# A change to a kernel

A Trainium2 kernel in raw Bass. Each change is traced through the code before it is run; then its result is given, and at the end why.

## The inputs

From the reference program:

~~~python
D_MODEL = 1024
BATCH = 1
SEQ = 256
DEPTH = 2
CHUNK = 64
Q_BLOCK = 128
N_MIXERS = 3
EPS = 1e-6
RET_HEADS = 4
RET_DK = D_MODEL
RET_DV = 2 * D_MODEL
RET_HK = RET_DK // RET_HEADS
RET_HV = RET_DV // RET_HEADS
RET_IN = 2 * RET_DK + 2 * RET_DV
ROPE_BASE = 10000.0
FOX_HEADS = 16
FOX_HD = 64
FOX_W = FOX_HEADS * FOX_HD
FOX_IN = 4 * FOX_W + FOX_HEADS
FOX_FORGET_BIAS = 2.0
GLA_HEADS = 4
GLA_DK = D_MODEL // 2
GLA_DV = D_MODEL
GLA_HK = GLA_DK // GLA_HEADS
GLA_HV = GLA_DV // GLA_HEADS
GLA_RANK = 16
GLA_TAU = 16.0
GLA_IN = 2 * GLA_DK + 2 * GLA_DV + GLA_RANK
MAX_POS_OFFSET = 100000
DEEPNORM_ALPHA = (2.0 * DEPTH) ** 0.25
DEEPNORM_BETA = (8.0 * DEPTH) ** -0.25
LN_EPS = 1e-5
NEG_INF = -1e30
CONV_KERNEL = 31
SHORT_KERNEL = 3
NSA_HEADS = 16
NSA_KV_HEADS = 4
NSA_GROUP = NSA_HEADS // NSA_KV_HEADS
HEAD_DIM = D_MODEL // NSA_HEADS
CMP_BLOCK = 32
CMP_STRIDE = 16
SLC_BLOCK = 64
SLC_TOP_N = 16
SLC_FORCED_LOCAL = 2
FORCE_BONUS = 1e4
WINDOW = 512
NSA_QBLK = 64
def setup_inputs(seed=0):
    out = dict(first_inputs(seed))
    for name, value in second_inputs(seed + 1).items():
        if name != "x":
            out[name + "_2"] = value
    return out
def setup_inputs(seed=0):
    import zlib
    import numpy as np
    out = dict(_drawn_inputs(seed))
    spreads = {}
    factors = {'norm_g': 3.479,
     'fox_b_f': 3.172,
     'fox_q_gain': 8.0,
     'fox_k_gain': 8.0,
     'final_g': 48.484,
     'conf_b_dw_2': 36.952,
     'conf_ln_g_2': 93.876,
     'conf_ln_b_2': 109.505}
    for name, (base, spread) in spreads.items():
        noise = np.random.default_rng([zlib.crc32(name.encode()), seed]).standard_normal(out[name].shape)
        drawn = base * np.exp(spread * noise) if base else spread * noise
        out[name] = __import__('jax').numpy.asarray(drawn.astype(out[name].dtype))
    for name, factor in factors.items():
        out[name] = (out[name] * factor).astype(out[name].dtype)
    return out
~~~

## The kernel

This version passes the check below. Parts that the changes do not touch are left out, as marked.

~~~python
from contextlib import ExitStack
import numpy as np
import concourse.bass as bass
from concourse import mybir
F32 = mybir.dt.float32
I32 = mybir.dt.int32
ACT = mybir.ActivationFunctionType
ALU = mybir.AluOpType
AX = mybir.AxisListType
P = 128
D = 1024
KB = D // P
T = 256
NT = T // P
CHUNK = 64
RH, RHK, RHV = 4, 256, 512
RV = RH * RHV
FH, FD = 16, 64
# ... lines 19 to 29 left out
RMS_EPS = 1e-6
LN_EPS = 1e-5
ALPHA = float((2.0 * 2) ** 0.25)
BIG = 1e30
RING = 3
UNITS = 4
MOD_BUFS = 5
COLS = 512
ROWS = 4
# ... lines 39 to 46 left out
V_C, V_NORM, V_CB, V_CG, V_CBETA, V_SC = 0, 1, 3, 4, 5, 6
V_DW = V_SC + STAPS
NVEC = V_DW + TAPS
REGION = 15360
C_IDENT, C_TRI, C_ONES = 0, 128, 256
# ... lines 52 to 65 left out
    half = RHK // 2
# ... lines 67 to 89 left out
PLAN = weight_plan()
CHUNK_AT = {key: n for n, key in enumerate(PLAN)}
PRE = len(PLAN)
# ... lines 93 to 99 stand in the diff
    g += [("mod_cols", 1, "D")] + [("ret_s", h, "D") for h in range(2)]
    g += [("ret_g", i, "A") for i in range(4, 6)] + [("ret_s", h, "D") for h in range(2, RH)]
    g += [("ret_o", i, "D") for i in range(4)]
    g += [("ret_g", i, "A") for i in range(6, 8)]
    g += [("ret_o", i, "D") for i in range(4, 8)]
    g += [("ret_uT", i, "S") for i in range(8)]
# ... lines 106 to 113 stand in the diff
    for i in range(FH + 3):
        if i < FH:
            g += [("fox_s", i, "D")]
        if 2 <= i < FH + 2:
            g += [("fox_pT", i - 2, "A")]
# ... lines 119 to 142 left out
BANKS = bank_plan()
BANK_AT = {(name, i): n for n, (name, i, _) in enumerate(BANKS)}
NBANK = 8
EMPTIER = {"A": "A", "D": "D", "S": "D"}
def emptied_by(n):
    who = EMPTIER[BANKS[n][2]]
    return who, sum(EMPTIER[b[2]] == who for b in BANKS[:n + 1])
# ... lines 150 to 160 left out
PRE_UNITS_COUNTED = sum(unit_counted(u) for u in range(2 * PRE))
def unit_bank(u):
    name, i = PLAN[u // 2]
# ... lines 164 to 171 stand in the diff
def build(nc, t, out):
    ctx = ExitStack()
    with ctx:
        def sb(name, shape, dt=F32):
            return ctx.enter_context(nc.sbuf_tensor(name, shape, dt))
        def sem(name):
            return ctx.enter_context(nc.semaphore(name))
        ring = sb("ring", [P, RING, ROWS * D])
        F32R = mybir.dt.float32r
        units_at = nc.sbuf_base
        units = sb("units", [P, UNITS, 2, ROWS * D // 2], F32R)
        mod_first = nc.alloc_sbuf_tensor_at("mod_first", [P, MOD_BUFS, 3 * D], F32, offset=units_at)
# ... lines 184 to 190 stand in the diff
        fence = sb("fence", [P, REGION])
        const = sb("const", [P, C_END])
        vec = sb("vec", [P, KB, NVEC])
        c_act = sb("c_act", [P, KB])
        in_scale = sb("in_scale", [P, KB])
        in_shift = sb("in_shift", [P, KB])
# ... lines 197 to 203 stand in the diff
        cum = sb("cum", [P, NT, FH])
        mx = sb("mx", [P, 2, 2])
        rsum = sb("rsum", [P, 2, 2])
        rinv = sb("rinv", [P, 2, 2])
        sumsq = sb("sumsq", [P, NT])
# ... lines 209 to 220 left out
        def region(at, *shape):
            n = int(np.prod(shape))
            v = R[:, at:at + n]
            if len(shape) == 2:
                return v.rearrange("p (a b) -> p a b", a=shape[0])
            if len(shape) == 3:
                return v.rearrange("p (a b c) -> p a b c", a=shape[0], b=shape[1])
            return v
        ident = const[:, C_IDENT:C_IDENT + P]
# ... lines 230 to 235 left out
        xn = region(0, NT, D)
# ... lines 237 to 245 left out
        acc = region(12288, 3 * D)
        decay = region(12288, RH, T)
        dec_p = region(13312, 2, 3 * P)
        half_rows = region(3072, 2, 512)
# ... lines 250 to 260 stand in the diff
        prob = region(13056, 2, 384)
        probT = region(13824, 4, 384)
        u_pad = region(0, KB, TAPS - 1 + T)
# ... lines 264 to 270 left out
        final_row = region(14336, D)
# ... lines 272 to 283 left out
        e_acc = region(7168, NT, D)
# ... lines 285 to 289 left out
        out_g = gate[:, :]
        out_b = region(13312, D)
# ... lines 292 to 297 left out
        acc_seeded = sem("acc_seeded")
# ... lines 299 to 301 left out
        small_loaded = sem("small_loaded")
        bf_loaded = sem("bf_loaded")
# ... lines 304 to 310 left out
        affine_low = sem("affine_low")
# ... lines 312 to 317 left out
        emptied = {"A": sem("bank_emptied_by_scalar"), "D": sem("bank_emptied_by_vector")}
        c_ready = sem("c_ready")
        acc_clear = sem("acc_clear")
        sumsq_ready = sem("sumsq_ready")
        root_asked = sem("root_asked")
        root_ready = sem("root_ready")
        xn_ready = sem("xn_ready")
# ... lines 325 to 330 left out
        logf_in = sem("logf_in")
# ... lines 332 to 353 left out
        gate_emptied = sem("gate_emptied")
        up_emptied = sem("up_emptied")
# ... lines 356 to 359 left out
        vector_step = sem("vector_step")
# ... lines 361 to 396 left out
        def unit_parts(n, half):
            size = ROWS * D // 2
            src = ring[:, n % RING, half * size:(half + 1) * size]
            dst = [units[:, (2 * n + half) % UNITS, i, :] for i in range(2)]
# ... lines 401 to 428 left out
        def sweeps(eng, body, before=None):
# ... lines 430 to 443 left out
        def _(sp):
# ... lines 445 to 460 left out
            for n in range(PRE):
                if n >= RING:
                    sp.wait_ge(unit_ready, 2 * (n - RING) + 2)
                dst, src = pre_load(n)
# ... lines 465 to 468 left out
            def expert(e, q, more, number):
                for j in range(PER_EXPERT):
                    sp.wait_ge(unit_ready, e * (2 * PER_EXPERT) + 2 * (PRE + j - RING) + 2)
                    if j < 2 * PAIRS:
                        w = t["moe_w_gate_2"] if j % 2 == 0 else t["moe_w_up_2"]
                        src = w[0].rearrange("e (k p) n -> e p k n", p=P)[
                            bass.ds(e - number * NE, 1), :, :, (j // 2) * COLS:(j // 2 + 1) * COLS]
                        dst = as_cols(ring[:, (PRE + j) % RING], KB)
                    else:
                        r = (j - 2 * PAIRS) * ROWS
                        src = t["moe_w_down_2"][0].rearrange("e (r p) n -> e p r n", p=P)[
                            bass.ds(e - number * NE, 1), :, r:r + ROWS, :]
                        dst = as_rows(ring[:, (PRE + j) % RING], ROWS)
                    sp.dma_start(dst, src.rearrange("o p k n -> (o p) k n")).then_inc(slot_filled[(PRE + j) % RING], 16)
# ... lines 483 to 488 left out
        def _(pe):
            mm = nc.tensor.matmul
            def take_bank(name, i):
                n = BANK_AT[name, i]
                if n >= NBANK:
                    who, count = emptied_by(n - NBANK)
                    pe.wait_ge(emptied[who], count)
                return psum[:, n % NBANK, :]
            def wait_emptied(name, i):
                who, count = emptied_by(BANK_AT[name, i])
                pe.wait_ge(emptied[who], count)
# ... lines 500 to 506 left out
            def transpose_in(name, src, ready=None):
                banks = [take_bank(name, g) for g in range(4)]
                for tt in range(NT):
                    if ready is not None:
                        ready(tt)
                    for g in range(4):
                        for j in range(2):
                            last = nc.tensor.transpose(banks[g][:, j * T + tt * P:j * T + (tt + 1) * P],
# ... lines 515 to 521 stand in the diff
                    w = unit(n, half, lambda a: as_cols(a, 4))
# ... lines 523 to 528 stand in the diff
                            last.then_inc(bank_filled, 1)
                    if half == 0:
                        last.then_inc(weights_used, 1)
            def feature_chunk(name, i, ready=None):
# ... lines 533 to 580 left out
            def modulation_columns(i):
# ... lines 582 to 586 left out
                for m in range(2 * KB):
                    last = mm(b[:, m:m + 1], acc[:, m * P:(m + 1) * P], ones[:, 0:1], start=True, stop=True)
                last.then_inc(bank_filled, 1)
            def modulation_gate(i):
                for half in range(2):
# ... lines 592 to 599 stand in the diff
                    feature_chunk(name, c, (lambda g: pe.wait_ge(affine_low, g + 1)) if (name, c) == ("ret_q", 0) else None)
            for c in range(4):
                token_chunk("ret_v", c)
# ... lines 603 to 609 left out
            def ret_read(h):
# ... lines 611 to 613 left out
                mm(b, p[:, 0:P], rv[:, 0, cols_h], start=True, stop=True).then_inc(bank_filled, 1)
                b = take_bank("ret_o", 2 * h + 1)
                mm(b, p[:, P:2 * P], rv[:, 0, cols_h], start=True, stop=False)
                mm(b, p[:, 2 * P:3 * P], rv[:, 1, cols_h], start=False, stop=True).then_inc(bank_filled, 1)
# ... lines 618 to 620 left out
            wait_emptied("ret_k", RH - 1)
# ... lines 622 to 632 left out
            for h in range(RH):
                pe.wait_ge(ret_u_ready, 2 * (h + 1))
                for g in range(2 * h, 2 * h + 2):
                    b = take_bank("ret_uT", g)
                    for j in range(2):
                        for tt in range(NT):
                            last = nc.tensor.transpose(b[:, j * T + tt * P:j * T + (tt + 1) * P],
                                                       rg[:, tt, (2 * g + j) * P:(2 * g + j + 1) * P], ident)
                    last.then_inc(bank_filled, 1)
# ... lines 642 to 648 stand in the diff
                for k in range(KB):
                    f = b[:, 2 * tt * FH:2 * (tt + 1) * FH]
# ... lines 651 to 659 stand in the diff
                feature_chunk("fox_g", c)
            pe.wait_ge(logf_ready, 1)
            b = take_bank("fox_cum", 0)
            mm(b[:, 0:FH], tri, logf[:, 0, :], start=True, stop=True)
            mm(b[:, FH:2 * FH], ones, logf[:, 0, :], start=True, stop=False)
            mm(b[:, FH:2 * FH], tri, logf[:, 1, :], start=False, stop=True)
            mm(b[0:FH, P:2 * P], logf[:, 0, :], tri, start=True, stop=True)
            mm(b[0:FH, 2 * P:3 * P], logf[:, 0, :], ones, start=True, stop=False)
            mm(b[0:FH, 2 * P:3 * P], logf[:, 1, :], tri, start=False, stop=True).then_inc(bank_filled, 1)
            wait_emptied("fox_q", 3)
            transpose_in("fox_qT", fq_tok)
            wait_emptied("fox_k", 3)
# ... lines 672 to 681 stand in the diff
            def fox_turn(h):
                b = take_bank("fox_pT", h)
                pe.wait_ge(probs_ready, h + 1)
                for j in range(3):
                    last = nc.tensor.transpose(b[:, j * P:(j + 1) * P], prob[:, h % 2, j * P:(j + 1) * P], ident)
# ... lines 687 to 696 left out
            for i in range(FH + 3):
                if i < FH:
                    if i % 4 == 0:
                        wait_emptied("fox_qT", i // 4)
# ... lines 701 to 768 left out
            def wide_product(e, q, j):
# ... lines 770 to 773 left out
                for half in range(2):
                    w = expert_unit(e, q, j, half, lambda a: as_cols(a, 4))
                    for k in range(4):
                        kk = 4 * half + k
# ... lines 778 to 833 left out
        def _(act):
            act.dma_start(x[:, :, :], t["x"][0].rearrange("(t p) d -> p t d", p=P)).then_inc(x_loaded, 16)
            act.dma_start(pos_i, t["positions"][0:1, :].to_broadcast([P, T])).then_inc(pos_loaded, 16)
            act.dma_start(wf[:, :, :], cols(w_fox, 4 * D, FH)).then_inc(small_loaded, 16)
            act.dma_start(w_router[:, :, :], cols(t["moe_w_router_2"][0], 0, NE)).then_inc(small_loaded, 16)
            for j in range(2):
                act.dma_start(gains[j * FD:(j + 1) * FD, 0:1], t["fox_q_gain"].rearrange("a d -> d a")
                              ).then_inc(small_loaded, 16)
                act.dma_start(gains[j * FD:(j + 1) * FD, 1:2], t["fox_k_gain"].rearrange("a d -> d a")
                              ).then_inc(small_loaded, 16)
            def bank(name, i):
                n = BANK_AT[name, i]
                act.wait_ge(bank_filled, n + 1)
                return psum[:, n % NBANK, :]
            def pairs(b):
                return b.rearrange("p (j n) -> p j n", j=2)
            def wait_emptied(name, i):
                who, count = emptied_by(BANK_AT[name, i])
                act.wait_ge(emptied[who], count)
            split = [0]
            def highs_until(n):
                for m in range(split[0], n + 1):
                    act.wait_ge(slot_filled[m % RING], 16 * (m // RING + 1))
                    parts = used_units(m)
                    for half, narrow in parts:
                        if 2 * m + half >= UNITS:
                            act.wait_ge(*released(2 * m + half - UNITS))
                        src, dst = unit_parts(m, half)
                        if narrow:
                            src, dst = narrow(src), [narrow(d) for d in dst]
                        nc.scalar.copy(dst[0], src).then_inc(unit_high, 3 - len(parts))
                split[0] = max(split[0], n + 1)
            def square_rows(junk, ready=None):
# ... lines 867 to 875 stand in the diff
                    n = 4 * i + g
                    if n >= 2:
                        act.wait_ge(affine_low, n - 1)
                    for j in range(2):
                        k = 2 * g + j
                        last = nc.scalar.activation(affine_t[:, 2 * (g % 2) + j, :], b[:, j, :], ACT.Identity,
                                                    scale=in_scale[:, k:k + 1], bias=in_shift[:, k:k + 1])
                    last.then_inc(emptied["A"], 1)
            def high_in(name, dst, n=4):
                for g in range(n):
                    nc.scalar.copy(dst[:, 2 * g:2 * g + 2, :], pairs(bank(name, g))).then_inc(bank_high, 1)
            act.wait_ge(x_loaded, 16)
            square_rows(xn)
            wait_emptied("vecs", 0)
            nc.scalar.activation(c_act[:, :], vec[:, :, V_C], ACT.Silu).then_inc(c_ready, 1)
            act.wait_ge(small_loaded, 6 * 16)
            nc.scalar.copy(wf_r[:, :, 0:FH], wf[:, :, :]).then_inc(wf_ready, 1)
# ... lines 893 to 897 left out
            wait_emptied("mod_cols", 0)
# ... lines 899 to 903 left out
            wait_emptied("ret_k", RH - 1)
            for c in range(4):
                for tt in range(NT):
                    nc.scalar.copy(rv[:, tt, c * 512:(c + 1) * 512], bank("ret_v", 2 * c + tt)
                                   ).then_inc(emptied["A"], 1)
                highs_until(CHUNK_AT["ret_v", c] + 2)
            act.wait_ge(mod_used, 2 * KB)
            for c in range(4):
# ... lines 912 to 914 left out
                if c == 1:
                    act.wait_ge(bank_filled, BANK_AT["mod_cols", 1] + 1)
                    act.dma_start(decay, t["decay"].rearrange("p (h n) -> p h n", h=RH)).then_inc(decay_loaded, 16)
# ... lines 918 to 920 left out
            square_rows(xn1, lambda tt: wait_emptied("ret_y", 2 * tt + 1))
            affine(1)
            highs_until(CHUNK_AT["ret_out", 3] + 2)
            for s, name in enumerate(("fox_q", "fox_k")):
                for c in range(2):
                    for tt in range(NT):
# ... lines 927 to 931 left out
                        nc.scalar.activation(fsq[:, n % 2, :], b, ACT.Square).then_inc(fox_sq, 1)
                    highs_until(CHUNK_AT[name, c] + 2)
                if s == 0:
                    act.wait_ge(logf_in, 1)
                    nc.scalar.activation(logf_t[:, 1, :], logf_t[:, 1, :], ACT.Exp).then_inc(scalar_step, 1)
                    act.wait_ge(scalar_step, 1)
                    nc.scalar.activation(logf_t[:, 1, :], logf_t[:, 1, :], ACT.Ln, bias=1.0).then_inc(logf_mid, 1)
            for c in range(2):
                for tt in range(NT):
                    nc.scalar.copy(fv[:, tt, c * 512:(c + 1) * 512], bank("fox_v", 2 * c + tt)
                                   ).then_inc(emptied["A"], 1)
                highs_until(CHUNK_AT["fox_v", c] + 2)
            for c in range(2):
                for g in range(2 * c, 2 * c + 2):
                    nc.scalar.activation(fgT[:, 2 * g:2 * g + 2, :], pairs(bank("fox_g", g)), ACT.Silu
                                         ).then_inc(emptied["A"], 1)
# ... lines 948 to 955 stand in the diff
                    if i >= 2:
                        act.wait_ge(bank_filled, BANK_AT["fox_pT", i - 2] + 1)
                    nc.scalar.activation(prob[:, i % 2, 0:P], logits[:, i % 2, 0:P], ACT.Exp,
                                         bias=mx[:, i % 2, 0:1], accum_out=rsum[:, i % 2, 0:1])
                    nc.scalar.activation(prob[:, i % 2, P:3 * P], logits[:, i % 2, P:3 * P], ACT.Exp,
                                         bias=mx[:, i % 2, 1:2], accum_out=rsum[:, i % 2, 1:2]).then_inc(probs_exp, 1)
                if i >= 2:
                    h = i - 2
                    if h >= 4:
                        act.wait_ge(bank_filled, BANK_AT["fox_o", (h - 4) // 2] + 1)
                    nc.scalar.copy(probT[:, h % 4, :], bank("fox_pT", h)[:, 0:3 * P]).then_inc(emptied["A"], 1)
            highs_until(CHUNK_AT["fox_out", 1] + 1)
            wait_emptied("fox_o", KB - 1)
            act.dma_start(final_row, t["final_g"].to_broadcast([P, D])).then_inc(final_loaded, 16)
            square_rows(xn1, lambda tt: wait_emptied("fox_y", 2 * tt + 1))
            def load_rows(g, b):
                act.dma_start(rows_gb[:, 0, :], g.to_broadcast([P, D])).then_inc(rows_loaded, 16)
                act.dma_start(rows_gb[:, 1, :], b.to_broadcast([P, D])).then_inc(rows_loaded, 16)
            act.wait_ge(x_ready, NT)
            load_rows(t["ln_mix_g_2"][0:1, :], t["ln_mix_b_2"][0:1, :])
            def diagonal(n):
                k8, k = TENSOR_TAPS[n]
                nc.scalar.activation(diags[:, n % DIAGS, :], ident, ACT.Identity,
                                     scale=vec[:, k8, V_DW + k:V_DW + k + 1]).then_inc(diag_ready, 1)
            def take_taps(k8):
                nc.scalar.activation(conv[:, k8, :], bank("conf_taps", k8)[:, 0:T], ACT.Identity,
                                     bias=vec[:, k8, V_CB:V_CB + 1]).then_inc(emptied["A"], 1)
            high_in("x2T", xr[:, 0])
            highs_until(CHUNK_AT["fox_out", 1] + 2)
            for c in range(2):
                for i in range(2):
                    nc.scalar.activation(half_gate[:, c, 2 * i:2 * i + 2, :], pairs(bank("conf_g", 2 * c + i)), ACT.Tanh,
                                         scale=0.5).then_inc(emptied["A"], 1)
# ... lines 989 to 1002 left out
            for g in range(4):
# ... lines 1004 to 1007 left out
                for j in range(2):
                    k = 2 * g + j
                    last = nc.scalar.activation(tmp[:, j, :], b[:, j, :], ACT.Silu,
                                                scale=vec[:, k, V_CG:V_CG + 1], bias=vec[:, k, V_CBETA:V_CBETA + 1])
# ... lines 1012 to 1058 left out
            def expert(e, q, more, number):
# ... lines 1060 to 1064 left out
                for c in range(PAIRS):
# ... lines 1066 to 1069 left out
                    act.wait_ge(up_emptied, e * PAIRS + c + 1)
                    nc.scalar.activation(e_s[:, (q * PAIRS + c) % 2, :], psum[:, 4 + (q * 2 * PAIRS + 2 * c) % 4, :],
                                         ACT.Silu).then_inc(gate_emptied, 1)
# ... lines 1073 to 1088 left out
            sweeps(act, expert, start_second)
        @block.gpsimd
        def _(pool):
# ... lines 1092 to 1108 stand in the diff
        def _(dve):
            v = nc.vector
            steps = [0]
            def step(ins):
                steps[0] += 1
                ins.then_inc(vector_step, 1)
                dve.wait_ge(vector_step, steps[0])
            def bank(name, i):
                n = BANK_AT[name, i]
                dve.wait_ge(bank_filled, n + 1)
                return psum[:, n % NBANK, :]
            def pairs(b):
                return b.rearrange("p (j n) -> p j n", j=2)
            def wait_emptied(name, i):
                who, count = emptied_by(BANK_AT[name, i])
                dve.wait_ge(emptied[who], count)
# ... lines 1125 to 1127 left out
            def lows_until(n):
                for m in range(split[0], n + 1):
                    parts = used_units(m)
                    for half, narrow in parts:
                        dve.wait_ge(unit_high, 2 * m + half + 3 - len(parts))
                        src, dst = unit_parts(m, half)
                        if narrow:
                            src, dst = narrow(src), [narrow(d) for d in dst]
                        low(dst[1], src, dst[0]).then_inc(unit_ready, 3 - len(parts))
                split[0] = max(split[0], n + 1)
            def low_in(name, dst, n=4):
                for g in range(n):
                    dve.wait_ge(bank_high, high_count(BANK_AT[name, g]))
# ... lines 1141 to 1143 left out
            def ask_root(name, src, scale, eps):
                n = ROOTS.index(name)
                w = ROOT_WIDTH.get(name, NT)
                v.tensor_scalar(root_in[:, n % 2, 0:w], src, scale, eps, ALU.mult, ALU.add).then_inc(root_asked, 1)
            def root(name):
                n = ROOTS.index(name)
                dve.wait_ge(root_ready, n + 1)
                return root_out[:, n % 2, :]
# ... lines 1152 to 1170 left out
            v.memset(acc, 0.0).then_inc(acc_clear, 1)
            v.tensor_copy(vec[:, :, :].rearrange("p k n -> p (k n)"), bank("vecs", 0)[:, 0:KB * NVEC]
                          ).then_inc(emptied["D"], 1)
            def modulation_first(k):
                if k == 0:
                    dve.wait_ge(acc_seeded, 16)
# ... lines 1177 to 1182 left out
            def modulation(n):
                k, half = n // 2, n % 2
                if n == 0:
                    dve.wait_ge(acc_seeded, 32)
                dve.wait_ge(mod_filled[half], 16 * (n // 2 + 1))
                a = acc[:, half * 1536:(half + 1) * 1536]
                if n >= 2:
# ... lines 1190 to 1201 stand in the diff
                v.tensor_copy(in_shift[:, :], b[:, 0:KB]).then_inc(emptied["D"], 1)
                wait_emptied("mod_cols", i)
            def split_affine(i):
                for g in range(4):
# ... lines 1206 to 1208 left out
                    low(xr[:, 1, 2 * g:2 * g + 2, :], a, high).then_inc(affine_low, 1)
# ... lines 1210 to 1214 left out
            def gated_residual(name):
                for i in range(4):
                    xi = x[:, i // 2, (i % 2) * 512:(i % 2 + 1) * 512]
                    step(v.tensor_tensor(y_tmp[:, i % 2, :], bank(name, i), gate[:, (i % 2) * 512:(i % 2 + 1) * 512],
# ... lines 1219 to 1225 stand in the diff
            dve.wait_ge(wf_ready, 1)
            v.tensor_tensor(wf_r[:, :, FH:2 * FH], wf[:, :, :], wf_r[:, :, 0:FH].bitcast(F32), ALU.subtract
                            ).then_inc(wf_ready, 1)
            lows_until(0)
# ... lines 1230 to 1233 left out
            v.memset(acc, 0.0).then_inc(acc_clear, 1)
# ... lines 1235 to 1256 left out
            def ret_decay(h):
# ... lines 1258 to 1260 left out
                if h >= 2:
                    dve.wait_ge(bank_filled, BANK_AT["ret_o", 2 * (h - 2) + 1] + 1)
# ... lines 1263 to 1267 left out
            ret_decay(0)
            ret_decay(1)
            lows_until(CHUNK_AT["ret_g", 2] + 2)
# ... lines 1271 to 1278 stand in the diff
                step(last)
                for tt in range(NT):
# ... lines 1281 to 1288 left out
                wait_emptied("ret_g", 2 * h + 1)
                for tt in range(NT):
                    g = rg[:, tt, h * RHV:(h + 1) * RHV]
# ... lines 1292 to 1317 stand in the diff
                    v.tensor_reduce(head_sq[:, n % 2, :], fsq[:, n % 2, :].rearrange("p (h d) -> p h d", d=FD),
                                    AX.X, ALU.add).then_inc(fox_sq_used, 1)
                    dve.wait_ge(fox_sq_used, n + 1)
                    ask_root(f"{key}{i}", head_sq[:, n % 2, :], 1.0 / FD, RMS_EPS)
                    r = root(f"{key}{i}")[:, 0:8].unsqueeze(2).to_broadcast([P, 8, FD])
                    v.tensor_tensor(dst[:, tt, c * 512:(c + 1) * 512].rearrange("p (h d) -> p h d", d=FD),
                                    b.rearrange("p (h d) -> p h d", d=FD), r, ALU.mult).then_inc(emptied["D"], 1)
# ... lines 1325 to 1329 left out
            v.scalar_tensor_tensor(logf[:, :, :].rearrange("p t h -> p (t h)"), f, 0.0, logf_t[:, 1, :],
                                   ALU.min, ALU.subtract).then_inc(logf_ready, 1)
            unit_heads("fox_k", "fk", fk_tok, 1)
            for key in (("fox_v", 0), ("fox_v", 1), ("fox_g", 0)):
# ... lines 1334 to 1340 stand in the diff
            for i in range(FH + 3):
                if i < FH:
                    b = bank("fox_s", i)
# ... lines 1344 to 1362 left out
                if i >= 4 and i % 2 == 0:
                    g = (i - 4) // 2
                    u = fgT[:, g, :]
                    step(v.tensor_tensor(u, bank("fox_o", g)[:, 0:T], u, ALU.mult))
                    step(v.tensor_copy(fuT[0][:, g, :], u))
# ... lines 1368 to 1379 stand in the diff
            lows_until(CHUNK_AT["fox_out", 1] + 2)
            step(v.memset(u_pad[:, :, 0:TAPS - 1], 0.0))
# ... lines 1382 to 1385 left out
            def tap(i, k):
                if i == CONV_BY_VECTOR - 1 and k < CONV_SHARED:
                    return
                if k == 0:
                    ins = v.tensor_scalar(conv[:, i, :], u_pad[:, i, 0:T], vec[:, i, V_DW:V_DW + 1],
                                          vec[:, i, V_CB:V_CB + 1], ALU.mult, ALU.add)
                else:
# ... lines 1393 to 1396 left out
                    ins = v.scalar_tensor_tensor(conv[:, i, :], u_pad[:, i, k:k + T], vec[:, i, V_DW + k:V_DW + k + 1],
                                                 conv[:, i, :], ALU.mult, ALU.add)
                if k == TAPS - 1:
                    ins.then_inc(conv_ready, 1)
                else:
                    ins.then_inc(vector_step, 1)
# ... lines 1403 to 1405 left out
            for c in range(2):
                lows_until(CHUNK_AT["conf_g", c] + 2)
                for g in range(2 * c, 2 * c + 2):
                    wait_emptied("conf_g", g)
                    v.scalar_tensor_tensor(u_pad[:, 2 * g:2 * g + 2, TAPS - 1:], half_gate[:, c, 2 * (g % 2):2 * (g % 2) + 2, :],
                                           1.0, pairs(bank("conf_a", g)), ALU.add, ALU.mult).then_inc(emptied["D"], 1)
# ... lines 1412 to 1437 left out
            for g in range(4):
                wait_emptied("conf_nT", g)
                step(v.tensor_copy(conf_uT[0][:, 2 * g:2 * g + 2, :], pairs(conf_t[:, g % 2, :])))
                low(conf_uT[1][:, 2 * g:2 * g + 2, :], pairs(conf_t[:, g % 2, :]), conf_uT[0][:, 2 * g:2 * g + 2, :]
                    ).then_inc(conf_low, 1)
            lows_until(CHUNK_AT["conf_out", 1] + 1)
            def layer_norm(name, n, y, z, g_row=rows_gb[:, 0, :], b_row=rows_gb[:, 1, :]):
# ... lines 1445 to 1457 stand in the diff
                    ask_root(f"{name}_{tt}", meanvar[:, tt, 1:2], 1.0, LN_EPS)
                    if tt == 0:
                        dve.wait_ge(rows_loaded, 32 * n)
                    step(v.scalar_tensor_tensor(z[:, tt, :], z[:, tt, :], meanvar[:, tt, 0:1], g_row, ALU.subtract, ALU.mult))
                    r = root(f"{name}_{tt}")
                    v.scalar_tensor_tensor(x[:, tt, :], z[:, tt, :], r[:, 0:1], b_row, ALU.mult, ALU.add).then_inc(x_ready, 1)
                dve.wait_ge(x_ready, NT * (n + 1))
# ... lines 1465 to 1471 stand in the diff
            lows_until(CHUNK_AT["conf_out", 1] + 2)
            for c in range(6):
                lows_until(CHUNK_AT["ffn_gate", c] + 2)
                for i in range(2 * c, min(2 * c + 2, FB // 2)):
# ... lines 1476 to 1481 left out
                    low(ffn_h[1][:, 2 * i:2 * i + 2, :], pairs(h), ffn_h[0][:, 2 * i:2 * i + 2, :]).then_inc(ffn_low, 1)
# ... lines 1483 to 1488 left out
            for c in range(2):
                lows_until(CHUNK_AT["sc_c", c] + 2)
                for g in range(2 * c, 2 * c + 2):
                    wait_emptied("sc_c", g)
                    v.tensor_tensor(ch[:, 2 * g:2 * g + 2, STAPS - 1:], sc_c[:, c, 2 * (g % 2):2 * (g % 2) + 2, :],
                                    pairs(bank("sc_h", g)), ALU.mult).then_inc(emptied["D"], 1)
# ... lines 1495 to 1529 left out
            v.tensor_tensor(rt[:, CH], rt[:, OH1], rt[:, OH2], ALU.add).then_inc(mask_ready, 1)
# ... lines 1531 to 1537 left out
            step(v.tensor_tensor(gate_of[:, :, :].rearrange("p e t -> p t e"), rt[:, C], rt[:, LG2], ALU.add))
            b = bank("rank", 0)
            step(v.tensor_tensor(rt[:, C], b[:, 0:NT * NE].rearrange("p (t e) -> p t e", t=NT), rt[:, CH], ALU.mult))
            step(v.memset(slot_of[:, :, :], -1.0))
# ... lines 1542 to 1549 stand in the diff
                ins.then_inc(turn_emptied, 1)
            dve.wait_ge(turn_emptied, 2)
            v.tensor_copy(big[:, 0:1], b[0:1, 0:1]).then_inc(emptied["D"], 1)
            dve.wait_ge(emptied["D"], ALL_EMPTIED["D"])
            dve.wait_ge(scatter_emptied, 1)
            dve.wait_ge(up_emptied, 2)
            dve.wait_ge(gate_emptied, 2)
            def low_unit(e, q, j):
                for half in range(2):
                    dve.wait_ge(unit_high, e * (2 * PER_EXPERT) + 2 * (PRE + j) + half + 1)
                    dst, src = expert_unit_parts(q, j, half, 1)
                    low(dst, src, expert_unit_parts(q, j, half, 0)[0]).then_inc(unit_ready, 1)
# ... lines 1562 to 1570 left out
            def expert(e, q, more, number):
# ... lines 1572 to 1577 left out
                for c in range(PAIRS):
# ... lines 1579 to 1581 left out
                    dve.wait_ge(gate_emptied, e * PAIRS + c + 3)
# ... lines 1583 to 1611 left out
            def start_second():
                v.tensor_scalar(slot_of[:, :, :], slot_of[:, :, :], float(P), None, ALU.subtract).then_inc(over_done, 1)
# ... lines 1614 to 1616 left out
                low_unit(NE, 0, 1)
                gathered(NE, 0)
# ... lines 1619 to 1626 stand in the diff
        'ln_ffn_b_2', 'conf_w_in_2', 'conf_w_dw_2', 'conf_b_dw_2', 'conf_ln_g_2', 'conf_ln_b_2', 'conf_w_out_2',
        'sc_w_in_2', 'sc_w_conv_2', 'sc_w_out_2', 'ffn_w_gate_2', 'ffn_w_up_2', 'ffn_w_down_2',
# ... lines 1629 to 1645 left out
~~~

## The check

Each version is built for the chip and then run in the instruction-level simulator with its race detector on. The run must end, and the outputs must be finite and agree with the reference within bounds. A version can fail by a data race, a semaphore race, a deadlock, NaN or inf, wrong values, a read of memory that it has not written, or a refusal by the build. The simulator fills memory that was never written with NaN and refuses most reads of bytes that still belong to an earlier tile. The race detector takes semaphore waits and drains, with what follows from them, as order. Queue order serves between TensorE's matmuls and transposes, except in the row-tile case below; on another engine it does not order a compute instruction's write after an earlier compute instruction's read, whatever the distance. It also counts as data races, when nothing orders them, two engines on one PSUM bank and 32-partition quadrant, reads included; two matmuls from different row tiles of one tiling mode into one bank and quadrant; and two Pool instructions in which different Q7 cores both read or both write the same 16 partitions, the cores being counted from each operand's start partition. A wait on an engine's compute instruction covers its earlier compute instructions. Most reads of SBUF or PSUM bytes last written under another tensor's name are refused, padding included.

## Change 1, to the kernel above

~~~diff
--- before.py
+++ after.py
@@ -93,7 +93,7 @@
 SWEEP = NE * PER_EXPERT
 assert PRE % 2 == 0 and SWEEP % 2 == 0 and SWEEP % RING == 0
 def bank_plan():
-    g = [("vecs", 0, "D"), ("mod_cols", 0, "D")] + [("x0T", i, "A") for i in range(4)]
+    g = [("vecs", 0, "D")] + [("x0T", i, "A") for i in range(4)] + [("mod_cols", 0, "D")]
     g += [("mod_gate", i, "D") for i in range(2)]
     g += [("ret_q", i, "D") for i in range(RH)] + [("ret_k", i, "D") for i in range(RH)]
     g += [("ret_v", i, "A") for i in range(8)] + [("ret_g", i, "A") for i in range(4)]
@@ -106,8 +106,8 @@
     g += [("ret_y", i, "D") for i in range(4)]
     g += [("mod_gate", 2 + i, "D") for i in range(2)]
     g += [("x1T", i, "A") for i in range(4)]
-    g += [("fox_f", 0, "D")]
-    g += [("fox_q", i, "D") for i in range(4)] + [("fox_k", i, "D") for i in range(4)]
+    g += [("fox_q", 0, "D"), ("fox_q", 1, "D"), ("fox_f", 0, "D"), ("fox_q", 2, "D"), ("fox_q", 3, "D")]
+    g += [("fox_k", i, "D") for i in range(4)]
     g += [("fox_v", i, "A") for i in range(4)] + [("fox_g", i, "A") for i in range(4)]
     g += [("fox_cum", 0, "D")]
     g += [("fox_qT", i, "A") for i in range(4)] + [("fox_kT", i, "D") for i in range(4)]
@@ -164,8 +164,8 @@
     if name in OUT_BANKS:
         return BANK_AT[OUT_BANKS[name], 3]
     return BANK_AT[name, min(2 * i + 1, FB // 2 - 1) if name.startswith("ffn") else 2 * i + 1]
-ROOTS = (["rms0"] + [f"ret{h}" for h in range(RH)] + ["rms1"] + [f"fq{i}" for i in range(4)]
-         + [f"fk{i}" for i in range(4)] + ["final", "conf"]
+ROOTS = (["rms0_0", "rms0_1"] + [f"ret{h}" for h in range(RH)] + ["rms1_0", "rms1_1"] + [f"fq{i}" for i in range(4)]
+         + [f"fk{i}" for i in range(4)] + ["final_0", "final_1", "conf"]
          + [f"{name}{tt}" for name in ("mix0_", "ffn0_", "mix1_", "out_") for tt in range(NT)])
 ROOT_WIDTH = {**{f"fq{i}": 8 for i in range(4)}, **{f"fk{i}": 8 for i in range(4)},
               **{name: 1 for name in ROOTS if "_" in name}}
@@ -184,7 +184,7 @@
         x = sb("x", [P, NT, D])
         xr_at = nc.sbuf_base
         xr = sb("xr", [P, 2, KB, T], F32R)
-        X = nc.alloc_sbuf_tensor_at("X", [P, D], F32, offset=xr_at)
+        X = nc.alloc_sbuf_tensor_at("X", [P, (KB + 1) * T], F32, offset=xr_at)
         region_at = nc.sbuf_base
         R = nc.alloc_sbuf_tensor_at("R", [P, REGION], F32, offset=region_at)
         H = nc.alloc_sbuf_tensor_at("H", [P, 2 * FB * T], F32R, offset=region_at)
@@ -197,7 +197,7 @@
         wf_r = sb("wf_r", [P, KB, 2 * FH], F32R)
         w_router = sb("w_router", [P, KB, NE])
         gains = sb("gains", [P, 2])
-        qk_gain = sb("qk_gain", [P, 1])
+        qk_gain = sb("qk_gain", [P, 2])
         bf_row = sb("bf_row", [P, FH])
         logf = sb("logf", [P, NT, FH])
         logf_t = sb("logf_t", [P, 2, NT * FH])
@@ -250,11 +250,12 @@
         ruT = split_region(0, RV // P, T)
         y_tmp = region(10240, 2, 512)
         wf = region(7424, KB, FH)
-        ncumT = X[0:FH, 0:T]
+        ncumT = X[:, 0:T]
         xn1 = region(8192, NT, D)
         fq_tok, fk_tok = region(0, NT, D), region(2048, NT, D)
         fv, fgT = region(4096, NT, D), region(6144, KB, T)
-        fqT, fkT = region(8192, KB, T), region(10240, KB, T)
+        fkT = region(10240, KB, T)
+        fqT = [region(8192, KB, T), X[:, T:T + KB * T].rearrange("p (k t) -> p k t", k=KB)]
         fuT = split_region(0, KB, T)
         fsq = region(12288, 2, 512)
         logits = region(12288, 2, 384)
@@ -515,7 +516,7 @@
                                                        src[:, tt, (2 * g + j) * P:(2 * g + j + 1) * P], ident)
                         if tt == NT - 1:
                             last.then_inc(bank_filled, 1)
-            def token_chunk(name, i):
+            def token_chunk(name, i, ready=None):
                 n = CHUNK_AT[name, i]
                 banks = [take_bank(name, NT * i + tt) for tt in range(NT)]
                 for half in range(2):
@@ -523,6 +524,8 @@
                     for tt in range(NT):
                         for k in range(4):
                             kk = 4 * half + k
+                            if ready is not None and tt == 0 and k % 2 == 0:
+                                ready(kk // 2)
                             left = [xr[:, h, kk, tt * P:(tt + 1) * P] for h in range(2)]
                             last = product(banks[tt], left, [a[:, k, :] for a in w], kk == 0, kk == KB - 1)
                         if half == 1:
@@ -592,8 +595,8 @@
                     b = take_bank("mod_gate", 2 * i + half)
                     mm(b, ones, acc[:, 2 * D + half * 512:2 * D + (half + 1) * 512], start=True, stop=True
                        ).then_inc(bank_filled, 1)
+            transpose_in("x0T", xn, lambda tt: pe.wait_ge(xn_ready, tt + 1))
             modulation_columns(0)
-            transpose_in("x0T", xn, lambda tt: pe.wait_ge(xn_ready, tt + 1))
             modulation_gate(0)
             for name in ("ret_q", "ret_k"):
                 for c in range(2):
@@ -642,7 +645,7 @@
             out_product("ret_out", ruT, RV // P, lambda g: wait_emptied("ret_uT", g))
             modulation_gate(1)
             transpose_in("x1T", xn1, lambda tt: pe.wait_ge(xn_ready, NT + tt + 1))
-            pe.wait_ge(affine_low, 8)
+            token_chunk("fox_q", 0, lambda g: pe.wait_ge(affine_low, 4 + g + 1))
             b = take_bank("fox_f", 0)
             pe.wait_ge(wf_ready, 2)
             for tt in range(NT):
@@ -651,9 +654,9 @@
                     mm(f, xr[:, 0, k, tt * P:(tt + 1) * P], wf_r[:, k, :], start=(k == 0), stop=False)
                     last = mm(f[:, 0:FH], xr[:, 1, k, tt * P:(tt + 1) * P], wf_r[:, k, 0:FH], start=False, stop=(k == KB - 1))
             last.then_inc(bank_filled, 1)
-            for name in ("fox_q", "fox_k"):
-                for c in range(2):
-                    token_chunk(name, c)
+            token_chunk("fox_q", 1)
+            token_chunk("fox_k", 0)
+            token_chunk("fox_k", 1)
             for c in range(2):
                 token_chunk("fox_v", c)
             for c in range(2):
@@ -672,10 +675,10 @@
             transpose_in("fox_kT", fk_tok)
             def fox_scores(h):
                 b = take_bank("fox_s", h)
-                part, blk = FD * (h % 2), h // 2
-                pick = ident[0:FH, h:h + 1].to_broadcast([FH, P])
+                blk = h // 2
+                pick = ident[:, h:h + 1].to_broadcast([P, P])
                 for tt, lo, n in ((0, 0, P), (1, P, T)):
-                    mm(b[:, lo:lo + n], fqT[part:part + FD, blk, tt * P:(tt + 1) * P], fkT[part:part + FD, blk, 0:n],
+                    mm(b[:, lo:lo + n], fqT[h % 2][:, blk, tt * P:(tt + 1) * P], fkT[:, blk, 0:n],
                        start=True, stop=False)
                     last = mm(b[:, lo:lo + n], pick, ncumT[:, 0:n], start=False, stop=True)
                 last.then_inc(bank_filled, 1)
@@ -867,9 +870,8 @@
                 for tt in range(NT):
                     if ready is not None:
                         ready(tt)
-                    last = nc.scalar.activation(junk[:, tt, :], x[:, tt, :], ACT.Square, scale=float(D) ** -0.5,
-                                                accum_out=sumsq[:, tt:tt + 1])
-                last.then_inc(sumsq_ready, 1)
+                    nc.scalar.activation(junk[:, tt, :], x[:, tt, :], ACT.Square, scale=float(D) ** -0.5,
+                                         accum_out=sumsq[:, tt:tt + 1]).then_inc(sumsq_ready, 1)
             def affine(i):
                 for g in range(4):
                     b = pairs(bank(f"x{i}T", g))
@@ -948,8 +950,10 @@
                 if c == 0:
                     highs_until(CHUNK_AT["fox_g", c] + 2)
             for g in range(4):
-                nc.scalar.activation(fqT[:, 2 * g:2 * g + 2, :], pairs(bank("fox_qT", g)), ACT.Identity,
-                                     scale=qk_gain[:, 0:1]).then_inc(emptied["A"], 1)
+                for odd in range(2):
+                    last = nc.scalar.activation(fqT[odd][:, 2 * g:2 * g + 2, :], pairs(bank("fox_qT", g)), ACT.Identity,
+                                                scale=qk_gain[:, odd:odd + 1])
+                last.then_inc(emptied["A"], 1)
             for i in range(FH + 2):
                 if i < FH:
                     act.wait_ge(logits_ready, i + 1)
@@ -1092,17 +1096,14 @@
             pool.dma_start(bf_row[:, :], t["fox_b_f"].to_broadcast([P, FH])).then_inc(bf_loaded, 16)
             nc.gpsimd.memset(neg_half[:, :], -0.5).then_inc(gpsimd_step, 1)
             pool.wait_ge(gpsimd_step, 1)
+            pool.wait_ge(acc_clear, 1)
+            pool.dma_start(acc[0:1, :], t["mod_b"][0:1, :]).then_inc(acc_seeded, 16)
             for n, name in enumerate(ROOTS):
-                if name in ("rms0", "ret0"):
-                    i = int(name == "ret0")
-                    if i == 0:
-                        pool.wait_ge(acc_clear, i + 1)
-                        pool.dma_start(acc[0:1, :], t["mod_b"][i:i + 1, :]).then_inc(acc_seeded, 16)
                 w = ROOT_WIDTH.get(name, NT)
                 pool.wait_ge(root_asked, n + 1)
                 nc.gpsimd.tensor_tensor(root_out[:, n % 2, 0:w], root_in[:, n % 2, 0:w], neg_half[:, 0:w], ALU.pow
                                         ).then_inc(root_ready, 1)
-                if name == "rms0":
+                if name == "rms0_1":
                     pool.wait_ge(acc_clear, 2)
                     pool.dma_start(acc[0:1, :], t["mod_b"][1:2, :]).then_inc(acc_seeded, 16)
         @block.vector
@@ -1190,12 +1191,13 @@
                     dve.wait_ge(mod_used, n - 1)
                 v.scalar_tensor_tensor(a, mod_w[:, half, :], c_act[:, k:k + 1], a, ALU.mult, ALU.add
                                        ).then_inc(mod_used, 1)
+            def rms(name, n, tt):
+                dve.wait_ge(sumsq_ready, NT * n + tt + 1)
+                ask_root(f"{name}_{tt}", sumsq[:, tt:tt + 1], 1.0, RMS_EPS)
+                return root(f"{name}_{tt}")[:, 0:1]
             def normalise(name, n, dst):
-                dve.wait_ge(sumsq_ready, n)
-                ask_root(name, sumsq[:, :], 1.0, RMS_EPS)
-                r = root(name)
                 for tt in range(NT):
-                    v.tensor_scalar(dst[:, tt, :], x[:, tt, :], r[:, tt:tt + 1], None, ALU.mult).then_inc(xn_ready, 1)
+                    v.tensor_scalar(dst[:, tt, :], x[:, tt, :], rms(name, n, tt), None, ALU.mult).then_inc(xn_ready, 1)
             def input_affine(i):
                 b = bank("mod_cols", i)
                 v.scalar_tensor_tensor(in_scale[:, :], b[:, KB:2 * KB], 1.0, vec[:, :, V_NORM + i], ALU.add, ALU.mult)
@@ -1219,7 +1221,7 @@
                                          ALU.mult))
                     v.tensor_tensor(xi, xi, y_tmp[:, i % 2, :], ALU.add).then_inc(emptied["D"], 1)
             wait_emptied("vecs", 0)
-            normalise("rms0", 1, xn)
+            normalise("rms0", 0, xn)
             angles()
             for k in range(KB):
                 modulation_first(k)
@@ -1271,8 +1273,6 @@
             ret_decay(2)
             ret_decay(3)
             for h in range(RH):
-                if h == 2:
-                    lows_until(CHUNK_AT["ret_g", 3] + 2)
                 b = [bank("ret_o", 2 * h + tt) for tt in range(NT)]
                 for tt in range(NT):
                     last = v.bn_stats(stats[:, tt, 0, :], b[tt])
@@ -1292,26 +1292,33 @@
                     v.tensor_tensor(g, g, half_rows[:, tt, :], ALU.mult).then_inc(ret_u_ready, 1)
                 dve.wait_ge(ret_u_ready, 2 * (h + 1))
             low_in("ret_uT", ruT, 8)
+            lows_until(CHUNK_AT["ret_g", 3] + 2)
             lows_until(CHUNK_AT["ret_out", 3] + 1)
             gated_residual("ret_y")
             gate_row(1)
-            normalise("rms1", 2, xn1)
+            normalise("rms1", 1, xn1)
             split_affine(1)
             lows_until(CHUNK_AT["ret_out", 3] + 2)
-            dve.wait_ge(small_loaded, 6 * 16)
-            dve.wait_ge(bf_loaded, 16)
             f = logf_t[:, 0, :]
-            f3 = f.rearrange("p (t h) -> p t h", t=NT)
-            b = bank("fox_f", 0)[:, 0:2 * NT * FH].rearrange("p (t j h) -> p t j h", t=NT, j=2)
-            step(v.tensor_tensor(f3, b[:, :, 0, :], bf_row[:, :].unsqueeze(1).to_broadcast([P, NT, FH]), ALU.add))
-            v.tensor_tensor(f3, f3, b[:, :, 1, :], ALU.add).then_inc(emptied["D"], 1)
-            wait_emptied("fox_f", 0)
-            v.scalar_tensor_tensor(logf_t[:, 1, :], f, -1.0, f, ALU.mult, ALU.min).then_inc(logf_in, 1)
-            step(v.tensor_tensor(qk_gain[:, :], gains[:, 0:1], gains[:, 1:2], ALU.mult))
-            step(v.tensor_scalar(qk_gain[:, :], qk_gain[:, :], float(FD) ** -0.5, None, ALU.mult))
+            def forget_gates():
+                dve.wait_ge(small_loaded, 6 * 16)
+                dve.wait_ge(bf_loaded, 16)
+                f3 = f.rearrange("p (t h) -> p t h", t=NT)
+                b = bank("fox_f", 0)[:, 0:2 * NT * FH].rearrange("p (t j h) -> p t j h", t=NT, j=2)
+                step(v.tensor_tensor(f3, b[:, :, 0, :], bf_row[:, :].unsqueeze(1).to_broadcast([P, NT, FH]), ALU.add))
+                v.tensor_tensor(f3, f3, b[:, :, 1, :], ALU.add).then_inc(emptied["D"], 1)
+                wait_emptied("fox_f", 0)
+                v.scalar_tensor_tensor(logf_t[:, 1, :], f, -1.0, f, ALU.mult, ALU.min).then_inc(logf_in, 1)
+                step(v.tensor_tensor(qk_gain[:, 0:1], gains[:, 0:1], gains[:, 1:2], ALU.mult))
+                step(v.tensor_scalar(qk_gain[:, 0:1], qk_gain[:, 0:1], float(FD) ** -0.5, None, ALU.mult))
+                step(v.tensor_copy(qk_gain[FD:P, 1:2], qk_gain[FD:P, 0:1]))
+                v.memset(qk_gain[0:FD, 1:2], 0.0)
+                step(v.memset(qk_gain[FD:P, 0:1], 0.0))
             def unit_heads(name, key, dst, s):
                 for i in range(4):
                     n = 4 * s + i
+                    if n == 2:
+                        forget_gates()
                     b = bank(name, i)
                     tt, c = i % 2, i // 2
                     dve.wait_ge(fox_sq, n + 1)
@@ -1334,7 +1341,8 @@
                 lows_until(CHUNK_AT[key] + 2)
             b = bank("fox_cum", 0)
             v.tensor_copy(cum[:, :, :].rearrange("p t h -> p (t h)"), b[:, 0:NT * FH])
-            v.tensor_scalar(ncumT[:, :], b[0:FH, P:3 * P], -1.0, None, ALU.mult).then_inc(emptied["D"], 1)
+            step(v.memset(ncumT, 0.0))
+            v.tensor_scalar(ncumT[0:FH, :], b[0:FH, P:3 * P], -1.0, None, ALU.mult).then_inc(emptied["D"], 1)
             for g in range(4):
                 v.tensor_copy(fkT[:, 2 * g:2 * g + 2, :], pairs(bank("fox_kT", g))).then_inc(emptied["D"], 1)
             wait_emptied("fox_kT", 3)
@@ -1368,12 +1376,9 @@
                     low(fuT[1][:, g, :], u, fuT[0][:, g, :]).then_inc(emptied["D"], 1)
             lows_until(CHUNK_AT["fox_out", 1] + 1)
             gated_residual("fox_y")
-            dve.wait_ge(sumsq_ready, 3)
-            ask_root("final", sumsq[:, :], 1.0, RMS_EPS)
-            r = root("final")
             dve.wait_ge(final_loaded, 16)
             for tt in range(NT):
-                v.scalar_tensor_tensor(x[:, tt, :], x[:, tt, :], r[:, tt:tt + 1], final_row, ALU.mult, ALU.mult
+                v.scalar_tensor_tensor(x[:, tt, :], x[:, tt, :], rms("final", 2, tt), final_row, ALU.mult, ALU.mult
                                        ).then_inc(x_ready, 1)
             dve.wait_ge(x_ready, NT)
             low_in("x2T", xr_parts)
@@ -1445,13 +1450,11 @@
                 for tt in range(NT):
                     for half in range(2):
                         hs = slice(half * 512, (half + 1) * 512)
-                        src, tell = y(tt, half)
-                        ins = v.scalar_tensor_tensor(z[:, tt, hs], x[:, tt, hs], ALPHA, src, ALU.mult, ALU.add)
-                        if tell is None:
-                            step(ins)
-                        else:
-                            ins.then_inc(tell[0], 1)
-                            dve.wait_ge(tell[0], tell[1])
+                        if y is not None:
+                            src, count = y(tt, half)
+                            v.scalar_tensor_tensor(z[:, tt, hs], x[:, tt, hs], ALPHA, src, ALU.mult, ALU.add
+                                                   ).then_inc(emptied["D"], 1)
+                            dve.wait_ge(emptied["D"], count)
                         last = v.bn_stats(stats[:, tt, half, :], z[:, tt, hs])
                     step(last)
                     step(v.bn_aggr(meanvar[:, tt, :], stats[:, tt, :, :].rearrange("p a b -> p (a b)")))
@@ -1465,7 +1468,7 @@
             def from_banks(name):
                 def y(tt, half):
                     i = 2 * tt + half
-                    return bank(name, i), (emptied["D"], emptied_by(BANK_AT[name, i])[1])
+                    return bank(name, i), emptied_by(BANK_AT[name, i])[1]
                 return y
             layer_norm("mix0", 1, from_banks("conf_y"), region(8448, NT, D))
             low_in("x3T", xr_parts)
@@ -1542,8 +1545,8 @@
             v.tensor_scalar(slot_of[:, 0:NE, :].rearrange("p e t -> p t e"), rt[:, C], -1.0, None, ALU.add
                             ).then_inc(scatter_emptied, 1)
             for q in range(2):
-                v.memset(e_acc[:, q, 0:512], 0.0).then_inc(gate_emptied, 1)
-                v.memset(e_acc[:, q, 512:1024], 0.0).then_inc(up_emptied, 1)
+                v.tensor_scalar(e_acc[:, q, 0:512], x[:, q, 0:512], ALPHA, None, ALU.mult).then_inc(gate_emptied, 1)
+                v.tensor_scalar(e_acc[:, q, 512:1024], x[:, q, 512:1024], ALPHA, None, ALU.mult).then_inc(up_emptied, 1)
             for q in range(2):
                 step(v.tensor_reduce(big[:, q:q + 1], b[0:1, 2 * NE:3 * NE], AX.X, ALU.max))
                 ins = v.tensor_scalar(over[:, :], big[:, q:q + 1], float(P), None, ALU.is_gt)
@@ -1619,8 +1622,7 @@
             select(0, 0)
             gathered(0, 0)
             sweeps(dve, expert, start_second)
-            layer_norm("out", 4, lambda tt, half: (e_acc[:, tt, half * 512:(half + 1) * 512], None),
-                       region(0, NT, D), out_g, out_b)
+            layer_norm("out", 4, None, e_acc, out_g, out_b)
     return nc
 _INS = ['x', 'c', 'positions', 'mod_w', 'mod_b', 'norm_g', 'ret_w_in', 'ret_w_out', 'fox_w_in', 'fox_b_f',
         'fox_q_gain', 'fox_k_gain', 'fox_w_out', 'final_g', 'ln_mix_g_2', 'ln_mix_b_2', 'ln_ffn_g_2',
~~~

### Trace

1. The diff, hunk by hunk.
- `bank_plan`: `mod_cols 0` moves behind `x0T`; `fox_f` moves between `fox_q 1` and `fox_q 2`.
- `ROOTS`: rms0, rms1 and final are split per token tile, each of width 1.
- `X` grows from D to 9·256 = 2304 floats over `xr`; `qk_gain` becomes [P,2].
- `ncumT` covers all partitions; `fqT` is a pair, the second in `X[:, 256:2304]`.
- `token_chunk` gains `ready`; `x0T` transposes precede `modulation_columns(0)`; `fox_f` follows `fox_q` chunk 0.
- `fox_scores` contracts over 128 partitions.
- `square_rows` increments `sumsq_ready` per tile; ACT writes both `fqT`.
- Pool: the first `mod_b` DMA precedes the loop, the second follows "rms0_1".
- DVE: `rms`, `normalise`; `lows_until(ret_g 3 + 2)` moves; `forget_gates`; the `ncumT` memset; the final norm; `layer_norm` with `y` None; `e_acc` seeded with ALPHA·x.

2. First banks. The order is vecs n=0, x0T n=1..4, mod_cols n=5, mod_gate n=6,7. PE issues vecs, the transposes, `modulation_columns(0)`, `modulation_gate(0)`, so the n-th `bank_filled` increment is bank n. ret_q 0 (n=8) needs vecs emptied. ret_q 1 (n=9) needs x0T 0, ret_q 2 and 3 need x0T 1 and 2, and ret_k 0 (n=12) needs x0T 3. ACT empties those in `affine(0)` after `wait_emptied("mod_cols", 0)`, which DVE supplies without any ret_q result. No cycle. The D order is still vecs, mod_cols, mod_gate. The transposes need `ident`; its load wait and the vecs code are in left-out lines. Their source is covered by `xn_ready, tt + 1`.

3. Fox banks. Ahead of fox_q 0 (call it p) stand ret_y ×4, mod_gate ×2, x1T ×4. So p-8 is ret_y 2, p+1 follows ret_y 3, fox_f follows mod_gate 2, fox_q 2 follows mod_gate 3 and fox_q 3 follows x1T 0. All are emptied by work that precedes fox_q. PE order q0, q1, f, q2, q3 matches. DVE empties n=0, n=1, then `forget_gates()` at n == 2, then n=2, 3: the plan's order again. For s=1, n runs 4..7, so the gates run once.

4. Could the later `logf_in` deadlock ACT? ACT waits for it only after the four squares of fox_q. The printed lines give DVE n=0 and n=1 nothing that depends on it. At n=2 DVE waits for bank fox_f, filled by PE after chunk 0, while PE's chunk 1 needs units already lowered by `lows_until(CHUNK_AT["ret_out", 3] + 2)`, which reaches fox_q 1. `logf_in` therefore arrives.

5. `token_chunk("fox_q", 0, ...)`. For tt=0, kk = 0, 2, 4, 6 gives waits on `affine_low` of 5, 6, 7, 8. Each group g of `split_affine(1)` writes blocks 2g, 2g+1 and increments once after the four of i=0. For tt=1 in half 0, groups 0 and 1 were already waited for; in half 1, groups 2 and 3. The removed wait for 8 also guarded fox_f, which now stands behind the wait for 8 on the same queue. Closed.

6. Roots. With two slots, rms0_0 is n=0, rms0_1 n=1, ret0 n=2. DVE writes `root_in[:, n % 2]` only after it waited for root n-2, so the Pool read is over. Pool writes `root_out` slot n%2 after `root_asked, n + 1`; that DVE instruction follows the reader of root n-2, and a wait on it covers that reader. In `v.tensor_scalar(..., rms(name, n, tt), ...)` the argument is evaluated first, so ask and wait precede the use. The names with "_" get width 1, and DVE writes width 1 as well. Pool waits `acc_clear, 2` after rms0_1, before ret0, as before; the dropped "ret0" branch did nothing.

7. `sumsq_ready` counts. Three calls give 6 increments; waits are 1,2 / 3,4 / 5,6. DVE now writes `xn[:,0]` while ACT may still square tile 1: ACT writes junk tile 1 and reads `x[:,1]`, disjoint from tile 0. In the final norm DVE writes `x[:,0]` after count 5, when ACT's read of that tile is complete. `sumsq` columns are separate too.

8. `X` over `xr`. `xr` is 4096 floats, `X` 2304, so it stays inside; `region_at` does not move. The DVE memset of `ncumT` follows `bank("fox_cum", 0)`, behind fox_g's matmuls on PE, the last readers of `xr`. ACT writes `fqT[1]` after bank fox_qT g, later still. The score matmuls read `X` bytes written under `X`: columns 0..255 by the memset plus 16 rows, 256..2303 by four groups. Afterwards x2T rewrites `xr[:, 0]` and, by `low_in`, `xr[:, 1]`, after PE's transposes and hence after the scores. No stale name is read.

9. Are the scores right? `qk_gain` column 0 is scaled, its upper half copied to column 1 under `step`, then column 1 rows 0..63 and column 0 rows 64..127 are zeroed. The copy is waited for before the zeroing of its source, and the last `step` covers the unmarked memset. ACT sees this through PE's `wait_emptied("fox_q", 3)` and the fox_qT bank. With `fqT[h % 2]` zero in the other head's half and `fkT` finite, the sum is the head's own 64 rows. `pick` over 128 rows selects row h of `ncumT`; rows 16..127 are zeros by the stepped memset. PE's `wait_emptied("fox_qT", i // 4)` follows `last`, the odd write, which covers the even one. Starts at 64 with 64 partitions keep input and output in one quadrant.

10. Does moving `lows_until(ret_g 3 + 2)` starve anyone? It lowers up to ret_out 1. PE's work through ret_uT needs chunks up to ret_g 3, lowered by `ret_g 2 + 2`. SP's loads of ret_out 2 and 3 need ret_g 3 and ret_out 0 lowered, both done. ACT's highs for ret_out 1 wait on PE's use of ret_g 3, not on these lows; highs for ret_out 2 need ret_out 0 used, which cannot precede ret_uT. DVE reaches the call after `low_in("ret_uT", ruT, 8)`. ACT's neighbouring lines are left out.

11. `layer_norm`. Bank callers receive `(bank, count)` and wait `emptied["D"]` as before. For "out", e_acc starts at ALPHA·x with `x` complete by `dve.wait_ge(x_ready, NT * (n + 1))`, and the former code added ALPHA·x afterwards: same sum. The seed keeps both increments. Is the last accumulation ordered before `bn_stats` on `e_acc[:, 0, :]`? The old first reader read `e_acc[:, 0, 0:512]` in the same place, then a `step` stood before the second half; now both halves are read with no step between. The DRAIN alone does not make a same-engine read-after-write safe, as the Trainium skill's VectorE page says, so this rests on waits in the left-out accumulation lines. No printed line shows a fault. The in-place `z` write comes after `step(last)`.

12. Weighing. Counts, banks and the aliasing close on printed lines. The riskiest new access is ACT's write of `fqT[1]` over `xr`, closed by the fox_qT bank wait behind fox_g's matmuls. The residual doubt is the order before the final `bn_stats`. The forecast is that the version will pass.

Verdict before the run: it passes the check (chance of passing: 85 in 100).

### Result

The version passed the check.

## Why change 1 passed

A near version failed with a data race:

~~~text
RaceCondition: Single-core race (core 0)
WRITE(qk_gain) without proper synchronization with prior op READ(qk_gain) which is DVE instruction #214, but this WRITE is only synchronized with DVE instructions through #213.
Prior Instruction I-14888 : DVE TensorCopy wait:S[vector_step]>=42 out=[dt.float32@qk_gain_set+129:[[2, 64], [1, 1]]] in=[dt.float32@qk_gain_set+128:[[2, 64], [1, 1]]] 
Current Instruction I-14890 : DVE Memset out=[dt.float32@qk_gain_set+128:[[2, 64], [1, 1]]] mode=Const constant=0  update:S[vector_step]++1
~~~

From that version to this one:

~~~diff
--- before.py
+++ after.py
@@ -1312,5 +1312,5 @@
                 step(v.tensor_tensor(qk_gain[:, 0:1], gains[:, 0:1], gains[:, 1:2], ALU.mult))
                 step(v.tensor_scalar(qk_gain[:, 0:1], qk_gain[:, 0:1], float(FD) ** -0.5, None, ALU.mult))
-                v.tensor_copy(qk_gain[FD:P, 1:2], qk_gain[FD:P, 0:1])
+                step(v.tensor_copy(qk_gain[FD:P, 1:2], qk_gain[FD:P, 0:1]))
                 v.memset(qk_gain[0:FD, 1:2], 0.0)
                 step(v.memset(qk_gain[FD:P, 0:1], 0.0))
~~~

The place that could most easily have broken is the in-place building of the two gain columns in `forget_gates`. `step(v.tensor_copy(qk_gain[FD:P, 1:2], qk_gain[FD:P, 0:1]))` reads column 0 of partitions 64 to 127, and `step(v.memset(qk_gain[FD:P, 0:1], 0.0))` overwrites those values. The `step` on the copy makes DVE wait on `vector_step` before either memset.

The near version lacked only that `step`. With rows of 2 floats, the message's offset 128 is partition 64, column 0, and 129 is partition 64, column 1. I-14888 therefore reads the 64 values that I-14890 zeroes, while I-14890 is synchronised with DVE only through #213, one short of the read, #214. The memset of `qk_gain[0:FD, 1:2]` in between touches other bytes and gives no wait. The deciding rule is the check's: on an engine other than TensorE, queue order does not order a compute instruction's write after an earlier compute instruction's read, whatever the distance.

The wider aliasing also holds. DVE writes `ncumT` only after `bank("fox_cum", 0)`, and ACT writes `fqT[1]` only after `bank("fox_qT", g)`. PE fills both behind the fox_g matmuls, the last printed readers of `xr` in that phase. Zeros in the other head's half, and in rows 16 to 127 of `ncumT`, keep the 128-row products equal to the 64-row and 16-row ones.

The trace in hindsight. The forecast was right. Step 9 decided the point the near run isolates: "the copy is waited for before the zeroing of its source". Steps 5 to 8 close the other new orders with counts that recount correctly: `affine_low` 5 to 8, six `sumsq_ready` increments, and 2304 floats of `X` inside the 4096 of `xr`. One remark is false as worded, without effect on the verdict: step 9 says that starts at 64 with 64 partitions keep input and output in one quadrant, but partitions 64 to 127 span two 32-partition quadrants; the two operands only start in the same one. Steps 4 and 10 took the chunk order of `weight_plan` from left-out lines, and step 2 rested on a left-out load wait for `ident`. Step 11 left open whether the last accumulation into `e_acc` is ordered before `bn_stats`. The pass settles these doubts for the checker; a chip run is not shown.

To carry over. When a change copies part of a small buffer and then clears the source on the same non-TensorE engine, check for a semaphore wait on the copy before the clear. The write after the read needs a wait or an explicit drain as much as a read after a write does.
